# A change to a kernel

A Trainium2 kernel in raw Bass. Each change is traced through the code before it is run; then its result is given, and at the end why.

## The inputs

From the reference program:

~~~python
D_MODEL = 1024
BATCH = 1
SEQ = 256
DEPTH = 2
GRID_W = 64
CTX_LEN = 256
HEAD_DIM = 64
ATTN_SCALE = HEAD_DIM ** -0.5
NA_HEADS = 8
NA_WIDTH = NA_HEADS * HEAD_DIM
WIN_ROWS = 8
WIN_COLS = 16
QCOL_BLK = 16
KCOL_BAND = QCOL_BLK + WIN_COLS
POOL_WINDOWS = (2, 4, 8, 16)
POOL_GROUPS = 4
POOL_GW = 128
POOL_WIDTH = POOL_GROUPS * POOL_GW
SWA_HEADS = 8
SWA_KV_HEADS = 2
SWA_GROUP = SWA_HEADS // SWA_KV_HEADS
SWA_WIDTH = SWA_HEADS * HEAD_DIM
SWA_KV_WIDTH = SWA_KV_HEADS * HEAD_DIM
SWA_WINDOW = 128
SWA_BLK = 128
ROPE_THETA = 10000.0
ROPE_AXIS_DIM = HEAD_DIM // 2
N_BRANCHES = 3
BRANCH_W = 512
IN_DIM = 3 * NA_WIDTH + POOL_WIDTH + SWA_WIDTH + 2 * SWA_KV_WIDTH + N_BRANCHES * D_MODEL
N_GROUPS = 4
EXP_PER_GROUP = 8
N_EXPERTS = N_GROUPS * EXP_PER_GROUP
TOP_K = 2
D_EXPERT = 512
MOE_BLK = 128
N_MOD = 6
NORM_EPS = 1e-6
NEG_INF = -1e30
kernel_name = 'hybrid_natten_pool_swa_hmoe_dit'
_drawn_inputs = setup_inputs
def setup_inputs(seed: int = 0) -> dict:
    key = jax.random.key(seed)
    ks = jax.random.split(key, 23)
    f32 = jnp.float32
    def nrm(k, shape, std):
        return jax.random.normal(k, shape, f32) * std
    D = D_MODEL
    return {
        'x': nrm(ks[0], (BATCH, SEQ, D), 1.0),
        'c': nrm(ks[1], (BATCH, D), 1.0),
        'ctx': nrm(ks[2], (BATCH, CTX_LEN, D), 1.0),
        'c_ctx': nrm(ks[3], (D,), 1.0),
        'w_mod': nrm(ks[4], (DEPTH, D, N_MOD * D), D ** -0.5),
        'b_mod': nrm(ks[5], (DEPTH, N_MOD * D), 0.02),
        'norm1_g': 1.0 + nrm(ks[6], (DEPTH, D), 0.02),
        'norm2_g': 1.0 + nrm(ks[7], (DEPTH, D), 0.02),
        'w_in': nrm(ks[8], (DEPTH, D, IN_DIM), D ** -0.5),
        'rpb_a': nrm(ks[9], (DEPTH, NA_HEADS, 2 * WIN_ROWS - 1, 2 * WIN_COLS - 1), 0.5),
        'w_pool': nrm(ks[10], (DEPTH, POOL_GROUPS, POOL_GW, POOL_GW), POOL_GW ** -0.5),
        'pool_scale': 1.0 + nrm(ks[11], (DEPTH, POOL_WIDTH), 0.1),
        'sink_c': nrm(ks[12], (DEPTH, SWA_HEADS), 1.0),
        'w_branch': nrm(ks[13], (DEPTH, N_BRANCHES, BRANCH_W, D), BRANCH_W ** -0.5),
        'w_out': nrm(ks[14], (DEPTH, D, D), D ** -0.5),
        'w_router_group': nrm(ks[15], (DEPTH, D, N_GROUPS), D ** -0.5),
        'b_router_group': nrm(ks[16], (DEPTH, N_GROUPS), 0.01),
        'w_router_expert': nrm(ks[17], (DEPTH, D, N_EXPERTS), D ** -0.5),
        'b_router_expert': nrm(ks[18], (DEPTH, N_EXPERTS), 0.01),
        'w_exp_gate': nrm(ks[19], (DEPTH, N_EXPERTS, D, D_EXPERT), D ** -0.5),
        'w_exp_up': nrm(ks[20], (DEPTH, N_EXPERTS, D, D_EXPERT), D ** -0.5),
        'w_exp_down': nrm(ks[21], (DEPTH, N_EXPERTS, D_EXPERT, D), D_EXPERT ** -0.5),
        'final_g': 1.0 + nrm(ks[22], (D,), 0.02),
    }
def setup_inputs(seed=0):
    import zlib
    import numpy as np
    out = dict(_drawn_inputs(seed))
    spreads = {}
    factors = {'sink_c': 8.0, 'b_router_expert': 4.341, 'final_g': 8.031, 'b_router_group': 2.904}
    for name, (base, spread) in spreads.items():
        noise = np.random.default_rng([zlib.crc32(name.encode()), seed]).standard_normal(out[name].shape)
        drawn = base * np.exp(spread * noise) if base else spread * noise
        out[name] = jnp.asarray(drawn.astype(out[name].dtype))
    for name, factor in factors.items():
        out[name] = (out[name] * factor).astype(out[name].dtype)
    return out
~~~

## The kernel

This version passes the check below. Parts that the changes do not touch are left out, as marked.

~~~python
from contextlib import ExitStack
import concourse.bass as bass
from concourse import mybir
F32 = mybir.dt.float32
F32R = mybir.dt.float32r
BF16 = mybir.dt.bfloat16
I32 = mybir.dt.int32
U32 = mybir.dt.uint32
ALU = mybir.AluOpType
ACT = mybir.ActivationFunctionType
AX = mybir.AxisListType.X
P = 128
D = 1024
KC = D // P
SEQ = 256
NTOK = 2 * SEQ
DEPTH = 2
HD = 64
SBUF_TOP = 229344
HEADS = 8
ROWS, GW = 4, 64
SCALE = HD ** -0.5
IN_TILES = 5888 // P
COLS = {"aq": 0, "ak": 4, "av": 8, "u": 12, "cq": 16, "ck": 20, "cv": 21, "g": 22}
N_MOD = 6
MB = 384
MOD_BLOCKS, MBC = N_MOD * D // MB, MB // P
FIRST_MODS = -(-2 * D // MB)
EPS = 1e-6
NEG = -1e30
RPB_REPEATS = GW + 1
NG, EPG = 4, 8
NE = NG * EPG
FE = 512
BLK = 64
HALF = BLK // 2
LATENT, CONTEXT = slice(0, SEQ), slice(SEQ, NTOK)
CONST_COLS = {"ident": 128, "rot": 128, "mean": 128, "cos": 256, "sin": 256, "colok": 64, "colneg": 64,
# ... lines 39 to 43 left out
NCONST = _at
class Signal:
    def __init__(self, sem, counts):
        self.sem, self.counts, self.n, self.seen = sem, counts, 0, {}
    def tick(self, *step, by=1):
        self.n += by
        self.seen[step] = self.n
        return by
    def at(self, *step):
        return self.counts[step] if self.counts else 1
def mixer_jobs(l):
# ... lines 55 to 93 left out
    if both:
        jobs += [("ys", 0, 3)] + [("ys", 1, k) for k in range(4)]
    return jobs
def hybrid_block(nc, t, out, counts=None):
    signals = {}
    y_rows = nc.dram_tensor("y_rows", (3 * NTOK + BLK, D), F32).ap()
    w_branch = t["w_branch"].rearrange("l b k n -> l (b k) n")
    ctx = ExitStack()
    with ctx:
        def sb(name, shape, dt=F32):
            return ctx.enter_context(nc.sbuf_tensor(name, shape, dt))
        def signal(name):
            s = Signal(ctx.enter_context(nc.semaphore(name)), counts and counts[name])
            signals[name] = s
            return s
        def placed(name, shape, at, dt=F32):
            return nc.alloc_sbuf_tensor_at(name, shape, dt, offset=at)
        MOE_AT = SBUF_TOP - 96 * 1024
        ARENA_AT = MOE_AT - 46 * 1024
        HT_AT = ARENA_AT - 4 * KC * NTOK
        WS_AT = HT_AT - 3 * 4 * D
        xt = sb("xt", [P, KC, NTOK])
        ht = placed("ht", [P, KC, NTOK], HT_AT)
        arena = placed("arena", [P, 46 * 256], ARENA_AT)
        moe = placed("moe", [P, 96 * 256], MOE_AT)
        ws = placed("ws", [P, 3, 8, P], WS_AT)
        aux = sb("aux", [P, 4, 512])
        mrow = sb("mrow", [P, 512])
        ident, rot, mean_w = sb("ident", [P, P]), sb("rot", [P, P]), sb("mean_w", [P, P])
        cos, sin = sb("cos", [P, SEQ]), sb("sin", [P, SEQ])
        colok, colneg = sb("colok", [P, GW]), sb("colneg", [P, GW])
        edge = sb("edge", [P, 4, 16])
# ... lines 126 to 142 left out
        ps = ctx.enter_context(nc.psum_tensor("ps", [P, 8, 512], F32))
        def part(base, kib, size, *dims, dt=F32):
            v = base[:, int(kib * 256):int((kib + size) * 256)]
            if dt is not F32:
                v = v.bitcast(dt)
            if len(dims) == 2:
                v = v.rearrange("p (a b) -> p a b", b=dims[1])
            if len(dims) == 3:
                v = v.rearrange("p (a b c) -> p a b c", b=dims[1], c=dims[2])
            return v
# ... lines 153 to 162 left out
        ysb = [part(arena, 40 + 2 * i, 2) for i in range(3)]
        sq_tile = [part(arena, 32 + 4 * i, 4, KC, P) for i in range(2)]
        yg = [[part(arena, 16 + 8 * i + 4 * k, 4) for k in range(2)] for i in range(2)]
        act_g = [aux[:, i, 0:256] for i in range(3)]
        r = part(arena, 16, 8)
        place1 = part(arena, 33, 1)[:, 0:4 * (NE + 2)].rearrange("p (t e) -> p t e", t=4)
        wgu = [moe[:, 48 * 256 * i:(48 * i + 32) * 256].rearrange("p (k g n) -> p k g n", k=KC, g=2) for i in range(2)]
        wd = [part(moe, 48 * i + 32, 16, 4, D) for i in range(2)]
        mw = [part(moe, 12 * i, 12, KC, MB) for i in range(2)]
        w_hi = placed("w_hi", [P, 2, KC, P], MOE_AT + 24 * 1024, F32R)
        w_lo = placed("w_lo", [P, 3, KC, P], WS_AT, F32R)
        ys_hi = placed("ys_hi", [P, 12, NTOK], MOE_AT, F32R)
        ys_lo = [placed(f"y{b}_lo", [P, 4, NTOK], ARENA_AT + kib * 1024, F32R) for b, kib in enumerate((0, 24, 32))]
        ht_hi = placed("ht_hi", [P, KC, NTOK], MOE_AT + 32 * 1024, F32R)
        ht_lo = placed("ht_lo", [P, KC, NTOK], HT_AT, F32R)
        mt_hi = placed("mt_hi", [P, KC, NTOK], MOE_AT + 48 * 1024, F32R)
        mt_lo = placed("mt_lo", [P, KC, NTOK], ARENA_AT + 8 * 1024, F32R)
# ... lines 180 to 189 left out
        aux_flat = aux[:, :, :].rearrange("p a b -> p (a b)")
        pad = [aux_flat[:, i * 544:(i + 1) * 544].rearrange("p (s n) -> p s n", s=2) for i in range(2)]
        bias = [aux[:, i, :].rearrange("p (q r k) -> p q r k", q=2, r=ROWS) for i in range(4)]
        tile_bank, score_bank = [ps[:, i, :] for i in range(2)], ps[:, 2:4, :]
        prob_bank = ps[:, 4:6, :].rearrange("p b (k q) -> p (b k) q", q=SEQ)
        pv_bank, misc = ps[:, 6, :], ps[:, 7, :]
        names = """ident_in mean_in consts_in rows_in_done vecs_in router_in swa_in wst0 wst1 wst2 mwt0 mwt1 bias0 bias1 bias2
            bias3 gu_in0 gu_in1 wd_in0 wd_in1 y_saved0 y_saved1 yo_saved yt_saved yg_got0 yg_got1 out_saved
            in_turned in_copied prep vec_ready cond_silu cond_turned cond_cols sq_done mean_done rstd_sqrt
            rstd_done norm_mul norm_add h_hi h_lo w_hi_set w_lo_set mt_hi_set mt_lo_set vt_done vt_copied
            tile_done tile_copied rope_done rope_out qk_done max_done exp_done scaled pt_done pt_copied_d
            pt_copied_a pv_done pv_copied modp_done modp_copied modt_done mod_summed mod_ready pooled
            pool_done pool_copied bias_ready gate_done gate_tanh ys_hi_set ys_lo_set branches_ab branch_done
            merged out_done added dchain achain pchain logits_t logits_copied logits_done hturn_done
            hrow_copied r_exp r_onehot r_pos r_exp_done routed pick_set picko_set dest_set xt_done xt_copied
            gu_done silu_done hid_done0 hid_done1 hidt_done hidt_copied down_done0 down_done1 y_copied0
            y_copied1 xto_done xto_copied guo_done siluo_done hido_done hidto_done hidto_copied downo_done
            yo_copied comb_half comb comb_turned comb_added fin_scaled fin_turned fin_copied""".split()
        g = {n: signal(n) for n in names}
        ws_in = [g[f"wst{i}"] for i in range(3)]
        mw_in = [g[f"mwt{i}"] for i in range(2)]
        bias_in = [g[f"bias{i}"] for i in range(4)]
        gu_in, wd_in = [g["gu_in0"], g["gu_in1"]], [g["wd_in0"], g["wd_in1"]]
        y_saved = [g["y_saved0"], g["y_saved1"]]
        yg_got = [g["yg_got0"], g["yg_got1"]]
        hid_done, down_done = [g["hid_done0"], g["hid_done1"]], [g["down_done0"], g["down_done1"]]
        y_copied = [g["y_copied0"], g["y_copied1"]]
        def width(l):
            return NTOK if l == 0 else SEQ
        def streams(l):
            return [(0, LATENT), (1, CONTEXT)] if l == 0 else [(0, LATENT)]
        def kt_of(kind, h):
            return (ck[HD * (h % 2):HD * (h % 2) + HD, h // 4, :] if kind == "c"
                    else ak[HD * (h % 2):HD * (h % 2) + HD, h // 2, :])
        def q_of(kind):
            return cq if kind == "c" else aq
        def v_of(kind, h, tile):
            return (cv[:, tile, HD * (h // 4):HD * (h // 4) + HD] if kind == "c"
                    else av[:, tile, HD * h:HD * h + HD])
        def stream_items(l):
            items, now, later = [], [], []
            for j in mixer_jobs(l):
                if j[0] == "qk":
                    items += now
                    now, later = later, []
                if j[0] == "tile":
                    a = COLS[j[1]] + j[2]
                    items.append((t["w_in"][l, :, a * P:(a + 1) * P].rearrange("(k p) n -> p k n", p=P), 8, j))
                    items += now
                    now = []
                if j[0] == "pool":
                    items.append((t["w_pool"][l].rearrange("g c e -> c g e"), 4, j))
                if j[0] == "modp":
                    later.append((None, 0, j))
            items += now + later
            for n in range(KC):
                a = COLS["g"] + 16 + n
                items.append((t["w_in"][l, :, a * P:(a + 1) * P].rearrange("(k p) n -> p k n", p=P), 8, ("g2", n)))
                for b0, m in ((0, 8), (8, 4)):
                    items.append((w_branch[l, b0 * P:(b0 + m) * P, n * P:(n + 1) * P].rearrange("(k p) n -> p k n", p=P),
                                  m, ("wb", b0, n)))
            for n in range(KC):
                items.append((t["w_out"][l, :, n * P:(n + 1) * P].rearrange("(k p) n -> p k n", p=P), 8, ("wo", n)))
            return items
        def plan_banks():
            order = [("in", c) for c in range(KC)]
            for l in range(DEPTH):
                for j in mixer_jobs(l):
                    if j[0] == "tile":
                        order.append((l,) + j[1:])
                    if j[0] == "pool":
                        order += [(l, "pool", gr) for gr in range(4)]
                order += [(l, "g2", n) for n in range(KC)] + [(l, "wo", n) for n in range(KC)]
            return {step: i % 2 for i, step in enumerate(order)}
        tile_banks = plan_banks()
        ws_slots, split_order = {}, []
        for l in range(DEPTH):
            for _, _, j in stream_items(l):
                if j[0] != "modp":
                    ws_slots[(l, j)] = len(ws_slots) % 3
                if j[0] in ("tile", "g2", "wo") or (j[0] == "wb" and l == 0):
                    split_order.append((l, j))
        split_at = {item: i for i, item in enumerate(split_order)}
        def ws_release(l, job):
            if job[0] == "tile":
                return g["tile_done"], (l, job[1], job[2])
            if job[0] == "pool":
                return g["pool_done"], (l, 3)
            if job[0] == "g2":
                return g["gate_done"], (l, job[1])
            if job[0] == "wb" and job[1] == 0 and l == 0:
                return g["branches_ab"], (l, job[2])
            if job[0] == "wb":
                return g["branch_done"], (l, job[2])
            return g["out_done"], (l, job[1])
        block = ctx.enter_context(nc.Block())
        @block.sync
        def _(sp):
            def const(name, dst):
                a, b = CONST_AT[name]
                sp.dma_start(dst, t["consts"][:, a:b]).then_inc(g["consts_in"].sem, g["consts_in"].tick(name, by=16))
            for i, (src, c) in enumerate((("x", 0), ("ctx", 2))):
                sp.dma_start(rows_in[:, c:c + 2, :], t[src][0].rearrange("(t p) d -> p t d", p=P)) \
                    .then_inc(g["rows_in_done"].sem, g["rows_in_done"].tick(i, by=16))
            a, b = CONST_AT["ident"]
            sp.dma_start(ident[:, :], t["consts"][:, a:b]).then_inc(g["ident_in"].sem, g["ident_in"].tick(by=16))
            a, b = CONST_AT["mean"]
            sp.dma_start(mean_w[:, :], t["consts"][:, a:b]).then_inc(g["mean_in"].sem, g["mean_in"].tick(by=16))
            sp.dma_start(vec_rows[0:96, 0, :], t["b_mod"].rearrange("l (a p) -> (l a) p", p=P)) \
                .then_inc(g["vecs_in"].sem, g["vecs_in"].tick(0, by=16))
            for i, (name, n) in enumerate((("norm1_g", 16), ("norm2_g", 16), ("final_g", 8), ("pool_scale", 8))):
                src = t[name].rearrange("(a p) -> a p", p=P) if name == "final_g" else t[name].rearrange("l (a p) -> (l a) p", p=P)
                at = (0, 16, 32, 40)[i]
                sp.dma_start(vec_rows[at:at + n, 1, :], src).then_inc(g["vecs_in"].sem, g["vecs_in"].tick(1 + i, by=16))
            sp.dma_start(cond_rows[0:1, :], t["c"]).then_inc(g["vecs_in"].sem, g["vecs_in"].tick(5, by=16))
            sp.dma_start(cond_rows[1:2, :], t["c_ctx"].rearrange("(a d) -> a d", a=1)) \
                .then_inc(g["vecs_in"].sem, g["vecs_in"].tick(6, by=16))
            sp.dma_start(sink[:, :, :].rearrange("p l h -> p (l h)"),
                         t["sink_c"].rearrange("l h -> (l h)").partition_broadcast(P)) \
                .then_inc(g["vecs_in"].sem, g["vecs_in"].tick(7, by=16))
            mods = []
            def load_mod(l, n):
                i = len(mods)
                mods.append((l, n))
                if i >= 2:
                    sp.wait_ge(g["modp_done"].sem, g["modp_done"].at(*mods[i - 2]))
                sp.dma_start(mw[i % 2], t["w_mod"][l, :, n * MB:(n + 1) * MB].rearrange("(k p) n -> p k n", p=P)) \
                    .then_inc(mw_in[i % 2].sem, mw_in[i % 2].tick(l, n, by=16))
            def load_expert(e_src, slot, pieces=range(6)):
                for i in pieces:
                    if i < 4:
                        ks = slice(4 * (i // 2), 4 * (i // 2) + 4)
                        w = (t["w_exp_gate"], t["w_exp_up"])[i % 2]
                        sp.dma_start(wgu[slot][:, ks, i % 2, :], e_src(w).rearrange("(k p) n -> p k n", p=P)[:, ks, :]) \
                            .then_inc(gu_in[slot].sem, 16)
                    else:
                        ks = slice(2 * (i - 4), 2 * (i - 4) + 2)
                        sp.dma_start(wd[slot][:, ks, :], e_src(t["w_exp_down"]).rearrange("(k p) n -> p k n", p=P)[:, ks, :]) \
                            .then_inc(wd_in[slot].sem, 16)
            for n in range(FIRST_MODS):
                load_mod(0, n)
            for name, dst in (("rot", rot), ("cos", cos), ("sin", sin), ("colok", colok),
                              ("colneg", colneg), ("small", small), ("slots1", slots1)):
                const(name, dst[:, :])
            const("edge", edge[:, :, :].rearrange("p a b -> p (a b)"))
            const("tri", arena[:, 0:P])
            held = []
            for l in range(DEPTH):
                for src, m, job in stream_items(l):
                    if job[0] == "modp":
                        load_mod(job[1], job[2])
                    else:
                        slot = len(held) % 3
                        if len(held) >= 3:
                            last, step = held[-3]
                            sp.wait_ge(last.sem, last.at(*step))
                        sp.dma_start(ws[:, slot, 0:m, :], src).then_inc(ws_in[slot].sem, ws_in[slot].tick(l, job, by=16))
                        held.append(ws_release(l, job))
                sp.wait_ge(g["out_done"].sem, g["out_done"].at(l, KC - 1))
                load_expert(lambda w: w[l, 0], 0)
                load_expert(lambda w: w[l, 1], 1)
                with sp.Fori(1, NE // 2) as i:
                    for slot in range(2):
                        def source(w):
                            return w[l, bass.ds(2 * i + slot, 1)].rearrange("a k n -> (a k) n")
                        sp.wait_ge(g["hidt_done"].sem, NE * l + 2 * i + slot - 1)
                        load_expert(source, slot, range(4))
                        sp.wait_ge(down_done[slot].sem, 16 * l + i)
                        load_expert(source, slot, range(4, 6))
            sp.wait_ge(g["fin_copied"].sem, g["fin_copied"].at(1))
            sp.wait_ge(g["prep"].sem, g["prep"].at("fin", 1))
            sp.dma_start(out[0].rearrange("(t p) d -> p t d", p=P), hr[:, 0:2, :]) \
                .then_inc(g["out_saved"].sem, g["out_saved"].tick(0, by=16))
            sp.wait_ge(g["out_saved"].sem, 16)
        @block.tensor
        def _(pe):
            free = {}
            def claim(bank):
                if bank in free:
                    s, step = free.pop(bank)
                    pe.wait_ge(s.sem, s.at(*step))
            def next_tile_bank(*step):
                claim(tile_banks[step])
                return tile_banks[step]
            def product(l, job, bank, cols, hi, lo, ready=None, rows=range(KC), hi_at=0):
                slot, w = ws_slots[(l, job)], w_hi[:, split_at[(l, job)] % 2]
                pe.wait_ge(g["w_lo_set"].sem, g["w_lo_set"].at(l, job))
                for i, k in enumerate(rows):
                    if ready:
                        pe.wait_ge(g[ready].sem, g[ready].at(l, k))
                    a_hi, a_lo = hi[:, hi_at + i, 0:cols], lo[:, i, 0:cols]
                    pe.matmul(ps[:, bank, 0:cols], w[:, k, :], a_hi, start=(i == 0), stop=False)
                    pe.matmul(ps[:, bank, 0:cols], w[:, k, :], a_lo, start=False, stop=False)
                    mm = pe.matmul(ps[:, bank, 0:cols], w_lo[:, slot, k, :], a_hi, start=False, stop=(k == rows[-1]))
                return mm
            def weights(l, job):
                slot = ws_slots[(l, job)]
                pe.wait_ge(ws_in[slot].sem, ws_in[slot].at(l, job))
                return ws[:, slot]
            pe.wait_ge(g["ident_in"].sem, 16)
            pe.wait_ge(g["rows_in_done"].sem, 32)
            for c in range(KC):
                bank = next_tile_bank("in", c)
# ... lines 393 to 395 left out
                free[bank] = (g["prep"], ("xt", c)) if c % 2 else (g["in_copied"], (c,))
            pe.wait_ge(g["vecs_in"].sem, 16 * 8)
            pe.transpose(misc[:, 0:96], vec_rows[0:96, 0, :], ident[0:96, 0:96])
            pe.transpose(misc[:, 96:144], vec_rows[0:48, 1, :], ident[0:48, 0:48])
# ... lines 400 to 406 left out
            def modp(l, n):
                i = n_mod[0]
                n_mod[0] += 1
                claim(7)
                pe.wait_ge(mw_in[i % 2].sem, mw_in[i % 2].at(l, n))
                for k in range(KC):
                    q = k % 4
                    mm = pe.matmul(misc[32 * q:32 * q + 32, 0:MB], cond[:, k, :], mw[i % 2][:, k, :], start=(k < 4), stop=(k >= 4))
                mm.then_inc(g["modp_done"].sem, g["modp_done"].tick(l, n))
                free[7] = (g["modp_copied"], (l, n))
            def modt(l, n):
                claim(7)
                for q in range(MBC):
                    mm = pe.transpose(misc[:, q * P:(q + 1) * P], mrow[:, q * P:(q + 1) * P], ident[:, :])
                mm.then_inc(g["modt_done"].sem, g["modt_done"].tick(l, n))
                free[7] = (g["mod_summed"], (l, n))
            def mean(l, which, c):
                w = width(l) if which != "n1" else NTOK
                if c == 0:
                    claim(6)
                pe.wait_ge(g["sq_done"].sem, g["sq_done"].at(l, which, c))
                pe.matmul(pv_bank[:, 0:w], mean_w[:, :], sq[c % 3][:, 0:w], start=(c == 0), stop=(c == KC - 1)) \
                    .then_inc(g["mean_done"].sem, g["mean_done"].tick(l, which, c))
                if c == KC - 1:
                    free[6] = (g["rstd_sqrt"], (l, which))
            pe.wait_ge(g["mean_in"].sem, 16)
            for c in range(KC):
                mean(0, "n1", c)
# ... lines 435 to 437 left out
            for l in range(DEPTH):
                w_all = width(l)
                if l == 0:
                    pe.wait_ge(g["consts_in"].sem, g["consts_in"].at("tri"))
                for j in mixer_jobs(l):
                    if j[0] == "tile":
# ... lines 444 to 537 left out
                    bank = next_tile_bank(l, "g2", n)
# ... lines 539 to 562 left out
                    bank = next_tile_bank(l, "wo", n)
# ... lines 564 to 569 left out
                mean(l, "n2", KC - 1)
                pe.wait_ge(g["router_in"].sem, g["router_in"].at(l, 3))
                claim(6)
                for k in range(KC):
# ... lines 574 to 602 left out
                def pick_x(dst_bank, picks, sem, chunks=range(KC)):
                    for c in chunks:
                        for tile in range(nt):
                            mm = pe.matmul(ps[:, dst_bank, c * BLK:(c + 1) * BLK], hr[:, tile, c * P:(c + 1) * P], picks[:, tile, :],
                                           start=(tile == 0), stop=(tile == nt - 1))
                    if chunks[-1] == KC - 1:
                        mm.then_inc(sem, 1)
                def gate_up(bank, xs, w, sem):
                    for k in range(KC):
                        for j in range(2):
                            mm = pe.matmul(ps[BLK * j:BLK * j + BLK, bank, :].rearrange("p (g n) -> p g n", g=2), xs[:, k, :],
                                           w[:, k, :, 256 * j:256 * j + 256], start=(k == 0), stop=(k == KC - 1))
                    mm.then_inc(sem, 1)
                def turn_h(bank, src, sem):
                    for c in range(2):
                        mm = pe.transpose(ps[:, bank, c * P:(c + 1) * P], src[:, c * P:(c + 1) * P], ident[:, :])
                    mm.then_inc(sem, 1)
                def down(bank, src, w, sem):
                    for k in range(4):
                        for j in range(2):
                            mm = pe.matmul(ps[BLK * j:BLK * j + BLK, bank, :], src[:, k % 2, BLK * (k // 2):BLK * (k // 2) + BLK],
                                           w[:, k, 512 * j:512 * j + 512], start=(k == 0), stop=(k == 3))
                    mm.then_inc(sem, 1)
# ... lines 626 to 666 left out
                def mean_tile(tile):
                    if tile == 0:
                        claim(6)
                    pe.wait_ge(g["sq_done"].sem, g["sq_done"].at(*after, tile))
                    for c in range(KC):
                        mm = pe.matmul(pv_bank[:, tile * P:(tile + 1) * P], mean_w[:, :], sq_tile[tile % 2][:, c, :],
                                       start=(c == 0), stop=(c == KC - 1))
                    mm.then_inc(g["mean_done"].sem, g["mean_done"].tick(*after, tile))
# ... lines 675 to 698 left out
        def _(act):
            def chain(ins):
                ins.then_inc(g["achain"].sem, g["achain"].tick())
                act.wait_ge(g["achain"].sem, g["achain"].n)
            for c in range(1, KC, 2):
                act.wait_ge(g["in_turned"].sem, g["in_turned"].at(c))
                nc.scalar.activation(xt[:, c, :], tile_bank[c % 2], ACT.Copy).then_inc(g["prep"].sem, g["prep"].tick("xt", c))
            act.wait_ge(g["vecs_in"].sem, 16 * 8)
            nc.scalar.activation(cond_rows[0:2, :], cond_rows[0:2, :], ACT.Silu).then_inc(g["cond_silu"].sem, g["cond_silu"].tick(0))
            def modp_copy(l, n):
                act.wait_ge(g["modp_done"].sem, g["modp_done"].at(l, n))
                prev = (l, n - 1) if n else (l - 1, MOD_BLOCKS - 1)
                if prev[0] >= 0:
                    act.wait_ge(g["modt_done"].sem, g["modt_done"].at(*prev))
                nc.scalar.activation(mrow[:, 0:MB], misc[:, 0:MB], ACT.Copy).then_inc(g["modp_copied"].sem, g["modp_copied"].tick(l, n))
            def squares(l, which):
                w = width(l) if which != "n1" else NTOK
# ... lines 716 to 726 left out
                root(l, which, KC - 1)
            def root(l, which, last):
                w = width(l) if which != "n1" else NTOK
                act.wait_ge(g["mean_done"].sem, g["mean_done"].at(l, which, last))
                nc.scalar.activation(rs[:, 0:w], pv_bank[:, 0:w], ACT.Sqrt, bias=eps[:, 0:1]) \
                    .then_inc(g["rstd_sqrt"].sem, g["rstd_sqrt"].tick(l, which))
            def round_weights(l, job, ahead=2):
                i = split_at[(l, job)] + ahead
                if i < len(split_order) and split_order[i][0] == l and (l == 0 or split_order[i][1] != ("g2", 1) or job[0] == "g2"):
                    round_item(i)
            def round_item(i):
                item = split_order[i]
                slot = ws_slots[item]
                act.wait_ge(ws_in[slot].sem, ws_in[slot].at(*item))
                if i >= 2:
                    last, step = ws_release(*split_order[i - 2])
                    act.wait_ge(last.sem, last.at(*step))
                m = 4 if item[1][:2] == ("wb", 8) else KC
                nc.scalar.activation(w_hi[:, i % 2, 0:m], ws[:, slot, 0:m, :], ACT.Copy) \
                    .then_inc(g["w_hi_set"].sem, g["w_hi_set"].tick(*item))
            def shift(l, which, first):
                for c in range(KC):
                    act.wait_ge(g["norm_mul"].sem, g["norm_mul"].at(l, which, c))
                    both = streams(0) if which == "n1" else streams(l)
                    for s, cols in both:
                        ins = nc.scalar.activation(ht[:, c, cols], ht[:, c, cols], ACT.Identity,
                                                   bias=modv[:, l, s, first + c:first + c + 1])
                    ins.then_inc(g["norm_add"].sem, g["norm_add"].tick(l, which, c))
                    if which == "n1":
                        act.wait_ge(g["norm_add"].sem, g["norm_add"].at(l, which, c))
                        nc.scalar.activation(ht_hi[:, c, :], ht[:, c, :], ACT.Copy) \
                            .then_inc(g["h_hi"].sem, g["h_hi"].tick(l, c))
            for l in range(DEPTH):
# ... lines 760 to 847 left out
                def round_merged(n):
                    act.wait_ge(g["merged"].sem, g["merged"].at(l, n))
                    nc.scalar.activation(mt_hi[:, n, 0:w_all], mt[:, n, 0:w_all], ACT.Copy) \
                        .then_inc(g["mt_hi_set"].sem, g["mt_hi_set"].tick(l, n))
# ... lines 852 to 855 left out
                    nc.scalar.activation(aux[:, n % 2, 0:w_all], ps[:, tile_banks[(l, "g2", n)], 0:w_all], ACT.Tanh, scale=0.5) \
# ... lines 857 to 881 left out
                for step in range(2):
                    act.wait_ge(g["r_exp"].sem, g["r_exp"].at(l, "in", step))
                    buf = r[:, 256:256 + 4 * nt] if step == 0 else r[:, 288:288 + nt]
                    nc.scalar.activation(buf, buf, ACT.Exp).then_inc(g["r_exp_done"].sem, g["r_exp_done"].tick(l, step))
                act.wait_ge(g["routed"].sem, g["routed"].at(l))
                nb = w_all // BLK
                def save_rows(src, row, signal, first=0, rows=BLK):
                    for j in range(2):
                        at = BLK * j + first
                        act.dma_start(y_rows[bass.ds(row, rows), j * 512:(j + 1) * 512], src[at:at + rows, :]) \
                            .then_inc(signal.sem, 16)
# ... lines 893 to 945 left out
                def square_tile(tile):
                    act.wait_ge(g["comb_added"].sem, g["comb_added"].at(l, tile))
                    if tile >= 2:
                        act.wait_ge(g["mean_done"].sem, g["mean_done"].at(*after, tile - 2))
                    nc.scalar.activation(sq_tile[tile % 2], xt[:, :, tile * P:(tile + 1) * P], ACT.Square) \
                        .then_inc(g["sq_done"].sem, g["sq_done"].tick(*after, tile))
# ... lines 952 to 966 left out
        def _(dve):
            v = nc.vector
            def chain(ins):
                ins.then_inc(g["dchain"].sem, g["dchain"].tick())
                dve.wait_ge(g["dchain"].sem, g["dchain"].n)
# ... lines 972 to 981 left out
            def mod_sum(l, n):
                dve.wait_ge(g["modt_done"].sem, g["modt_done"].at(l, n))
                cols = slice(MBC * n, MBC * n + MBC)
                v.tensor_reduce(modv[:, l, :, cols], misc[:, 0:MB].rearrange("p (q j r) -> p r q j", q=MBC, j=4)[:, 0:2], AX, ALU.add) \
                    .then_inc(g["mod_summed"].sem, g["mod_summed"].tick(l, n))
                dve.wait_ge(g["mod_summed"].sem, g["mod_summed"].at(l, n))
                bm = colv[:, 48 * l + MBC * n:48 * l + MBC * n + MBC].unsqueeze(1).broadcast_to([P, 2, MBC])
                v.tensor_tensor(modv[:, l, :, cols], modv[:, l, :, cols], bm, ALU.add) \
                    .then_inc(g["mod_ready"].sem, g["mod_ready"].tick(l, n))
            def leave_weights(l, job, ahead=2):
                i = split_at[(l, job)] + ahead
                if i < len(split_order) and split_order[i][0] == l and (l == 0 or split_order[i][1] != ("g2", 1) or job[0] == "g2"):
                    leave_item(i)
            def leave_item(i):
                item = split_order[i]
                dve.wait_ge(g["w_hi_set"].sem, g["w_hi_set"].at(*item))
                m = 4 if item[1][:2] == ("wb", 8) else KC
                v.tensor_tensor(w_lo[:, ws_slots[item], 0:m], ws[:, ws_slots[item], 0:m, :], w_hi[:, i % 2, 0:m].bitcast(F32),
                                ALU.subtract).then_inc(g["w_lo_set"].sem, g["w_lo_set"].tick(*item))
            def gains(l, norm):
                dve.wait_ge(g["mod_ready"].sem, g["mod_ready"].at(l, (MOD_BLOCKS if l or norm else FIRST_MODS) - 1))
                first = KC * (1 + 3 * norm)
                for s in range(2):
                    ins = v.scalar_tensor_tensor(gain[:, norm, s, :], modv[:, l, s, first:first + KC], 1.0,
                                                 colv[:, 96 + 16 * norm + KC * l:96 + 16 * norm + KC * (l + 1)], ALU.add, ALU.mult)
                if norm:
                    chain(v.tensor_scalar(half_gate[:, :, :], modv[:, l, :, 2 * KC:3 * KC], 0.5, None, ALU.mult))
                else:
                    chain(ins)
            def reciprocal_rms(l, which):
                w = width(l) if which != "n1" else NTOK
                dve.wait_ge(g["rstd_sqrt"].sem, g["rstd_sqrt"].at(l, which))
                v.reciprocal(rs[:, 0:w], rs[:, 0:w]).then_inc(g["rstd_done"].sem, g["rstd_done"].tick(l, which))
                dve.wait_ge(g["rstd_done"].sem, g["rstd_done"].at(l, which))
            def leave_h(l, c):
                dve.wait_ge(g["h_hi"].sem, g["h_hi"].at(l, c))
                v.tensor_tensor(ht_lo[:, c, :], ht[:, c, :], ht_hi[:, c, :].bitcast(F32), ALU.subtract) \
                    .then_inc(g["h_lo"].sem, g["h_lo"].tick(l, c))
# ... lines 1020 to 1038 left out
            for l in range(DEPTH):
# ... lines 1040 to 1047 left out
                if l == 0:
                    dve.wait_ge(g["consts_in"].sem, g["consts_in"].at("tri"))
                    chain(v.tensor_copy(tri_b[:, :], arena[:, 0:P]))
                last_tr = {}
                for j in mixer_jobs(l):
# ... lines 1053 to 1071 left out
                    elif j[0] == "qk":
# ... lines 1073 to 1076 left out
                        if s == "x" and h == 0:
                            if kind == "c":
                                dve.wait_ge(g["swa_in"].sem, g["swa_in"].at(l))
                                dve.wait_ge(g["rope_out"].sem, g["rope_out"].at(l, "cq", 3))
                        if kind == "a" and s == "x":
# ... lines 1082 to 1126 left out
                def leave_merged(n):
                    dve.wait_ge(g["mt_hi_set"].sem, g["mt_hi_set"].at(l, n))
                    v.tensor_tensor(mt_lo[:, n, 0:w_all], mt[:, n, 0:w_all], mt_hi[:, n, 0:w_all].bitcast(F32), ALU.subtract) \
                        .then_inc(g["mt_lo_set"].sem, g["mt_lo_set"].tick(l, n))
# ... lines 1131 to 1156 left out
                        ins = v.scalar_tensor_tensor(xt[:, n, cols], ps[:, tile_banks[(l, "wo", n)], cols], half_gate[:, s, n:n + 1],
                                                     xt[:, n, cols], ALU.mult, ALU.add)
# ... lines 1159 to 1165 left out
                def tmp(at, *dims):
                    a = r[:, at:at + dims[0] * (dims[1] if len(dims) > 1 else 1)]
                    return a.rearrange("p (a b) -> p a b", b=dims[1]) if len(dims) > 1 else a
                def spread(a, m):
                    return a.unsqueeze(2).broadcast_to([P, nt, m])
# ... lines 1171 to 1185 left out
                down4, down8 = small[:, 0:4], small[:, 4:12]
                dve.wait_ge(g["router_in"].sem, g["router_in"].at(l, 3))
                chain(v.tensor_tensor(lg, misc[:, 0:64 * nt].rearrange("p (t n) -> p t n", n=64)[:, :, 0:36],
                                      br[:, :].unsqueeze(1).broadcast_to([P, nt, 36]), ALU.add))
                def top_one_hot(values, best, score, order, top, out, m):
                    chain(v.tensor_reduce(best, values, AX, ALU.max))
                    chain(v.tensor_tensor(score, values, spread(best, m), ALU.is_ge))
                    chain(v.tensor_tensor(score, score, order.unsqueeze(1).broadcast_to([P, nt, m]), ALU.mult))
                    chain(v.tensor_reduce(top, score, AX, ALU.max))
                    chain(v.tensor_tensor(out, score, spread(top, m), ALU.is_equal))
# ... lines 1196 to 1220 left out
                def set_pick(i, e, first, signal):
                    v.tensor_tensor(pick[i][:, 0:nt, :], place1[:, 0:nt, bass.ds(e, 1)].broadcast_to([P, nt, BLK]),
                                    slots1[:, bass.ds(first, BLK)].unsqueeze(1).broadcast_to([P, nt, BLK]), ALU.is_equal) \
                        .then_inc(signal.sem, 1)
# ... lines 1225 to 1277 left out
                def add_tile(tile):
                    cols, s = slice(tile * P, (tile + 1) * P), tile // 2
                    dve.wait_ge(g["comb_turned"].sem, g["comb_turned"].at(l, tile))
                    for c in range(KC):
                        ins = v.scalar_tensor_tensor(xt[:, c, cols], ps[:, 2 + 2 * (tile % 2) + c // 4, (c % 4) * P:(c % 4 + 1) * P],
                                                     modv[:, l, s, 5 * KC + c:5 * KC + c + 1], xt[:, c, cols], ALU.mult, ALU.add)
                    ins.then_inc(g["comb_added"].sem, g["comb_added"].tick(l, tile))
# ... lines 1285 to 1298 left out
        def _(pool):
            q = nc.gpsimd
            def chain(ins):
                ins.then_inc(g["pchain"].sem, g["pchain"].tick())
                pool.wait_ge(g["pchain"].sem, g["pchain"].n)
            for l in range(DEPTH):
# ... lines 1305 to 1308 left out
                for i, (dst, src) in enumerate((
# ... lines 1310 to 1312 left out
                        (br[:, NG:], t["b_router_expert"][l].partition_broadcast(P)))):
                    pool.dma_start(dst, src).then_inc(g["router_in"].sem, g["router_in"].tick(l, i, by=16))
                pool.wait_ge(g["norm_mul"].sem, g["norm_mul"].at(l, "n1", KC - 1))
                a, b = CONST_AT["swa"]
                pool.dma_start(aux[:, 3, :], t["consts"][:, a:b]).then_inc(g["swa_in"].sem, g["swa_in"].tick(l, by=16))
                ns = w_all // SEQ
                uv = u.rearrange("p g (s n) -> p g s n", n=SEQ)
# ... lines 1320 to 1373 left out
def constants():
    import numpy as np
    c = np.zeros((P, NCONST), np.float32)
    def put(name, a):
        lo, hi = CONST_AT[name]
        a = np.asarray(a, np.float32).reshape(P, -1)
        c[:, lo:lo + a.shape[1]] = a
    p = np.arange(P)
    put("ident", np.eye(P))
    rot = np.zeros((P, P))
    for m in range(P):
        rot[m + 16 if m % 32 < 16 else m - 16, m] = -1.0 if m % 32 < 16 else 1.0
    put("rot", rot)
    put("mean", np.full((P, P), 1.0 / D))
    tok = np.arange(SEQ)
    inv = (np.float32(10000.0) ** (-np.arange(0, 32, 2, dtype=np.float32) / np.float32(32))).astype(np.float32)
    where = np.where((p % 64 < 32)[:, None], (tok // GW)[None, :], (tok % GW)[None, :]).astype(np.float32)
    ang = where * inv[p % 16][:, None]
    put("cos", np.cos(ang))
    put("sin", np.sin(ang))
    col = np.arange(GW)
    start = np.clip(col - 8, 0, GW - 16)
    ok = (col[None, :] >= start[:, None]) & (col[None, :] < start[:, None] + 16)
    ok = np.concatenate([ok, ok])
    put("colok", ok)
    put("colneg", np.where(ok, 0.0, NEG))
    edge = np.ones((4, 16))
    for g in range(4):
        w = 2 << g
        for i in range(8):
            edge[g, i] = w / min(w, i + w // 2)
            edge[g, 8 + i] = w / min(w, 8 - i + w // 2)
    put("edge", np.broadcast_to(edge.reshape(1, 64), (P, 64)))
    small = np.zeros((P, 32))
    small[:, 0:4] = 4 - np.arange(4)
    small[:, 4:12] = 8 - np.arange(8)
    put("small", small)
    key = np.arange(SEQ)
    put("swa", np.stack([np.where(np.abs(key[None, :] - (128 * q + p)[:, None]) <= 128, 0.0, NEG) for q in range(2)], 1))
    put("tri", p[:, None] < p[None, :])
    put("slots1", np.broadcast_to(1 + np.arange(512), (P, 512)))
    return c
_INS = ["x", "c", "ctx", "c_ctx", "w_mod", "b_mod", "norm1_g", "norm2_g", "w_in", "rpb_a", "w_pool", "pool_scale",
        "sink_c", "w_branch", "w_out", "w_router_group", "b_router_group", "w_router_expert", "b_router_expert",
        "w_exp_gate", "w_exp_up", "w_exp_down", "final_g"]
def kernel(**inputs):
    import numpy as _np
    import concourse.bacc as _bacc
    from concourse import mybir as _mybir
    from concourse.bass_utils import run_bass_kernel_spmd as _run
    arrays = {f"in_{n}_dram": _np.ascontiguousarray(inputs[n]) for n in _INS}
    arrays["in_rpb_a_dram"] = _np.tile(inputs["rpb_a"], (1, 1, 1, RPB_REPEATS))
    arrays["in_consts_dram"] = constants()
    def build(counts):
        nc = _bacc.Bacc("TRN2", target_bir_lowering=False, num_devices=1)
        t = {n[3:-5]: nc.dram_tensor(n, a.shape, _mybir.dt.from_np(a.dtype), kind="ExternalInput").ap() for n, a in arrays.items()}
        out = nc.dram_tensor("out_0_dram", (1, SEQ, D), F32, kind="ExternalOutput").ap()
        return nc, hybrid_block(nc, t, out, counts)
    _, counts = build(None)
    nc, _ = build(counts)
    r = _run(nc, [arrays], core_ids=[0])
    return r.results[0]["out_0_dram"]
~~~

## The check

Each version is built for the chip and then run in the instruction-level simulator with its race detector on. The run must end, and the outputs must be finite and agree with the reference within bounds. A version can fail by a data race, a semaphore race, a deadlock, NaN or inf, wrong values, a read of memory that it has not written, or a refusal by the build. The simulator fills memory that was never written with NaN and refuses most reads of bytes that still belong to an earlier tile. The race detector takes semaphore waits and drains, with what follows from them, as order. Queue order serves between TensorE's matmuls and transposes, except in the row-tile case below; on another engine it does not order a compute instruction's write after an earlier compute instruction's read, whatever the distance. It also counts as data races, when nothing orders them, two engines on one PSUM bank and 32-partition quadrant, reads included; two matmuls from different row tiles of one tiling mode into one bank and quadrant; and two Pool instructions in which different Q7 cores both read or both write the same 16 partitions, the cores being counted from each operand's start partition. A wait on an engine's compute instruction covers its earlier compute instructions. Most reads of SBUF or PSUM bytes last written under another tensor's name are refused, padding included.

## Change 1, to the kernel above

~~~diff
--- before.py
+++ after.py
@@ -26,6 +26,8 @@
 MB = 384
 MOD_BLOCKS, MBC = N_MOD * D // MB, MB // P
 FIRST_MODS = -(-2 * D // MB)
+WEIGHT_SLOTS = 6
+DMA_SCRATCH = 4096
 EPS = 1e-6
 NEG = -1e30
 RPB_REPEATS = GW + 1
@@ -97,7 +99,6 @@
 def hybrid_block(nc, t, out, counts=None):
     signals = {}
     y_rows = nc.dram_tensor("y_rows", (3 * NTOK + BLK, D), F32).ap()
-    w_branch = t["w_branch"].rearrange("l b k n -> l (b k) n")
     ctx = ExitStack()
     with ctx:
         def sb(name, shape, dt=F32):
@@ -111,12 +112,12 @@
         MOE_AT = SBUF_TOP - 96 * 1024
         ARENA_AT = MOE_AT - 46 * 1024
         HT_AT = ARENA_AT - 4 * KC * NTOK
-        WS_AT = HT_AT - 3 * 4 * D
+        WS_AT = HT_AT - WEIGHT_SLOTS * 4 * D
         xt = sb("xt", [P, KC, NTOK])
         ht = placed("ht", [P, KC, NTOK], HT_AT)
         arena = placed("arena", [P, 46 * 256], ARENA_AT)
         moe = placed("moe", [P, 96 * 256], MOE_AT)
-        ws = placed("ws", [P, 3, 8, P], WS_AT)
+        ws = placed("ws", [P, WEIGHT_SLOTS, 8, P], WS_AT)
         aux = sb("aux", [P, 4, 512])
         mrow = sb("mrow", [P, 512])
         ident, rot, mean_w = sb("ident", [P, P]), sb("rot", [P, P]), sb("mean_w", [P, P])
@@ -166,11 +167,11 @@
         act_g = [aux[:, i, 0:256] for i in range(3)]
         r = part(arena, 16, 8)
         place1 = part(arena, 33, 1)[:, 0:4 * (NE + 2)].rearrange("p (t e) -> p t e", t=4)
-        wgu = [moe[:, 48 * 256 * i:(48 * i + 32) * 256].rearrange("p (k g n) -> p k g n", k=KC, g=2) for i in range(2)]
+        wgu = [moe[:, 48 * 256 * i:(48 * i + 32) * 256].rearrange("p (k n) -> p k n", k=KC) for i in range(2)]
         wd = [part(moe, 48 * i + 32, 16, 4, D) for i in range(2)]
         mw = [part(moe, 12 * i, 12, KC, MB) for i in range(2)]
         w_hi = placed("w_hi", [P, 2, KC, P], MOE_AT + 24 * 1024, F32R)
-        w_lo = placed("w_lo", [P, 3, KC, P], WS_AT, F32R)
+        w_lo = placed("w_lo", [P, WEIGHT_SLOTS, KC, P], WS_AT, F32R)
         ys_hi = placed("ys_hi", [P, 12, NTOK], MOE_AT, F32R)
         ys_lo = [placed(f"y{b}_lo", [P, 4, NTOK], ARENA_AT + kib * 1024, F32R) for b, kib in enumerate((0, 24, 32))]
         ht_hi = placed("ht_hi", [P, KC, NTOK], MOE_AT + 32 * 1024, F32R)
@@ -193,7 +194,7 @@
         tile_bank, score_bank = [ps[:, i, :] for i in range(2)], ps[:, 2:4, :]
         prob_bank = ps[:, 4:6, :].rearrange("p b (k q) -> p (b k) q", q=SEQ)
         pv_bank, misc = ps[:, 6, :], ps[:, 7, :]
-        names = """ident_in mean_in consts_in rows_in_done vecs_in router_in swa_in wst0 wst1 wst2 mwt0 mwt1 bias0 bias1 bias2
+        names = """ident_in mean_in consts_in rows_in_done vecs_in router_in swa_in wst0 wst1 wst2 wst3 wst4 wst5 mwt0 mwt1 bias0 bias1 bias2
             bias3 gu_in0 gu_in1 wd_in0 wd_in1 y_saved0 y_saved1 yo_saved yt_saved yg_got0 yg_got1 out_saved
             in_turned in_copied prep vec_ready cond_silu cond_turned cond_cols sq_done mean_done rstd_sqrt
             rstd_done norm_mul norm_add h_hi h_lo w_hi_set w_lo_set mt_hi_set mt_lo_set vt_done vt_copied
@@ -206,7 +207,7 @@
             y_copied1 xto_done xto_copied guo_done siluo_done hido_done hidto_done hidto_copied downo_done
             yo_copied comb_half comb comb_turned comb_added fin_scaled fin_turned fin_copied""".split()
         g = {n: signal(n) for n in names}
-        ws_in = [g[f"wst{i}"] for i in range(3)]
+        ws_in = [g[f"wst{i}"] for i in range(WEIGHT_SLOTS)]
         mw_in = [g[f"mwt{i}"] for i in range(2)]
         bias_in = [g[f"bias{i}"] for i in range(4)]
         gu_in, wd_in = [g["gu_in0"], g["gu_in1"]], [g["wd_in0"], g["wd_in1"]]
@@ -234,22 +235,21 @@
                     now, later = later, []
                 if j[0] == "tile":
                     a = COLS[j[1]] + j[2]
-                    items.append((t["w_in"][l, :, a * P:(a + 1) * P].rearrange("(k p) n -> p k n", p=P), 8, j))
+                    items.append((t["w_in"][l, a], 8, j))
                     items += now
                     now = []
                 if j[0] == "pool":
-                    items.append((t["w_pool"][l].rearrange("g c e -> c g e"), 4, j))
+                    items.append((t["w_pool"][l], 4, j))
                 if j[0] == "modp":
                     later.append((None, 0, j))
             items += now + later
             for n in range(KC):
                 a = COLS["g"] + 16 + n
-                items.append((t["w_in"][l, :, a * P:(a + 1) * P].rearrange("(k p) n -> p k n", p=P), 8, ("g2", n)))
+                items.append((t["w_in"][l, a], 8, ("g2", n)))
                 for b0, m in ((0, 8), (8, 4)):
-                    items.append((w_branch[l, b0 * P:(b0 + m) * P, n * P:(n + 1) * P].rearrange("(k p) n -> p k n", p=P),
-                                  m, ("wb", b0, n)))
+                    items.append((t["w_branch"][l, n, :, b0:b0 + m, :], m, ("wb", b0, n)))
             for n in range(KC):
-                items.append((t["w_out"][l, :, n * P:(n + 1) * P].rearrange("(k p) n -> p k n", p=P), 8, ("wo", n)))
+                items.append((t["w_out"][l, n], 8, ("wo", n)))
             return items
         def plan_banks():
             order = [("in", c) for c in range(KC)]
@@ -266,7 +266,7 @@
         for l in range(DEPTH):
             for _, _, j in stream_items(l):
                 if j[0] != "modp":
-                    ws_slots[(l, j)] = len(ws_slots) % 3
+                    ws_slots[(l, j)] = len(ws_slots) % WEIGHT_SLOTS
                 if j[0] in ("tile", "g2", "wo") or (j[0] == "wb" and l == 0):
                     split_order.append((l, j))
         split_at = {item: i for i, item in enumerate(split_order)}
@@ -313,18 +313,17 @@
                 mods.append((l, n))
                 if i >= 2:
                     sp.wait_ge(g["modp_done"].sem, g["modp_done"].at(*mods[i - 2]))
-                sp.dma_start(mw[i % 2], t["w_mod"][l, :, n * MB:(n + 1) * MB].rearrange("(k p) n -> p k n", p=P)) \
+                sp.dma_start(mw[i % 2], t["w_mod"][l, n]) \
                     .then_inc(mw_in[i % 2].sem, mw_in[i % 2].tick(l, n, by=16))
             def load_expert(e_src, slot, pieces=range(6)):
                 for i in pieces:
                     if i < 4:
-                        ks = slice(4 * (i // 2), 4 * (i // 2) + 4)
-                        w = (t["w_exp_gate"], t["w_exp_up"])[i % 2]
-                        sp.dma_start(wgu[slot][:, ks, i % 2, :], e_src(w).rearrange("(k p) n -> p k n", p=P)[:, ks, :]) \
+                        ks = slice(2 * i, 2 * i + 2)
+                        sp.dma_start(wgu[slot][:, ks], e_src(t["w_exp_gate_up"])[:, ks]) \
                             .then_inc(gu_in[slot].sem, 16)
                     else:
                         ks = slice(2 * (i - 4), 2 * (i - 4) + 2)
-                        sp.dma_start(wd[slot][:, ks, :], e_src(t["w_exp_down"]).rearrange("(k p) n -> p k n", p=P)[:, ks, :]) \
+                        sp.dma_start(wd[slot][:, ks, :], e_src(t["w_exp_down"])[:, ks, :]) \
                             .then_inc(wd_in[slot].sem, 16)
             for n in range(FIRST_MODS):
                 load_mod(0, n)
@@ -339,9 +338,9 @@
                     if job[0] == "modp":
                         load_mod(job[1], job[2])
                     else:
-                        slot = len(held) % 3
-                        if len(held) >= 3:
-                            last, step = held[-3]
+                        slot = len(held) % WEIGHT_SLOTS
+                        if len(held) >= WEIGHT_SLOTS:
+                            last, step = held[-WEIGHT_SLOTS]
                             sp.wait_ge(last.sem, last.at(*step))
                         sp.dma_start(ws[:, slot, 0:m, :], src).then_inc(ws_in[slot].sem, ws_in[slot].tick(l, job, by=16))
                         held.append(ws_release(l, job))
@@ -351,7 +350,7 @@
                 with sp.Fori(1, NE // 2) as i:
                     for slot in range(2):
                         def source(w):
-                            return w[l, bass.ds(2 * i + slot, 1)].rearrange("a k n -> (a k) n")
+                            return w[l, bass.ds(2 * i + slot, 1)].rearrange("a p k n -> (a p) k n")
                         sp.wait_ge(g["hidt_done"].sem, NE * l + 2 * i + slot - 1)
                         load_expert(source, slot, range(4))
                         sp.wait_ge(down_done[slot].sem, 16 * l + i)
@@ -611,7 +610,7 @@
                     for k in range(KC):
                         for j in range(2):
                             mm = pe.matmul(ps[BLK * j:BLK * j + BLK, bank, :].rearrange("p (g n) -> p g n", g=2), xs[:, k, :],
-                                           w[:, k, :, 256 * j:256 * j + 256], start=(k == 0), stop=(k == KC - 1))
+                                           w[:, k, 512 * j:512 * j + 512].rearrange("p (g n) -> p g n", g=2), start=(k == 0), stop=(k == KC - 1))
                     mm.then_inc(sem, 1)
                 def turn_h(bank, src, sem):
                     for c in range(2):
@@ -1415,17 +1414,31 @@
     return c
 _INS = ["x", "c", "ctx", "c_ctx", "w_mod", "b_mod", "norm1_g", "norm2_g", "w_in", "rpb_a", "w_pool", "pool_scale",
         "sink_c", "w_branch", "w_out", "w_router_group", "b_router_group", "w_router_expert", "b_router_expert",
-        "w_exp_gate", "w_exp_up", "w_exp_down", "final_g"]
+        "w_exp_gate_up", "w_exp_down", "final_g"]
+def tiled(name, inputs):
+    import numpy as np
+    if name == "w_exp_gate_up":
+        gate, up = (np.asarray(inputs[n]).reshape(DEPTH, NE, KC, P, 2, 256) for n in ("w_exp_gate", "w_exp_up"))
+        return np.stack([gate, up], 5).transpose(0, 1, 3, 2, 4, 5, 6).reshape(DEPTH, NE, P, KC, 2 * FE)
+    a = np.asarray(inputs[name])
+    if name == "w_exp_down":
+        return a.reshape(DEPTH, NE, 4, P, D).transpose(0, 1, 3, 2, 4)
+    if name == "w_pool":
+        return a.transpose(0, 2, 1, 3)
+    if name in ("w_in", "w_branch", "w_out", "w_mod"):
+        n = MB if name == "w_mod" else P
+        return a.reshape(DEPTH, -1, P, a.shape[-1] // n, n).transpose(0, 3, 2, 1, 4)
+    return a
 def kernel(**inputs):
     import numpy as _np
     import concourse.bacc as _bacc
     from concourse import mybir as _mybir
     from concourse.bass_utils import run_bass_kernel_spmd as _run
-    arrays = {f"in_{n}_dram": _np.ascontiguousarray(inputs[n]) for n in _INS}
+    arrays = {f"in_{n}_dram": _np.ascontiguousarray(tiled(n, inputs)) for n in _INS}
     arrays["in_rpb_a_dram"] = _np.tile(inputs["rpb_a"], (1, 1, 1, RPB_REPEATS))
     arrays["in_consts_dram"] = constants()
     def build(counts):
-        nc = _bacc.Bacc("TRN2", target_bir_lowering=False, num_devices=1)
+        nc = _bacc.Bacc("TRN2", target_bir_lowering=False, num_devices=1, dynamic_dma_scratch_size=DMA_SCRATCH)
         t = {n[3:-5]: nc.dram_tensor(n, a.shape, _mybir.dt.from_np(a.dtype), kind="ExternalInput").ap() for n, a in arrays.items()}
         out = nc.dram_tensor("out_0_dram", (1, SEQ, D), F32, kind="ExternalOutput").ap()
         return nc, hybrid_block(nc, t, out, counts)
~~~

### Trace

Step 1. The hunks in order.
- New constants: WEIGHT_SLOTS = 6, DMA_SCRATCH = 4096.
- The flat `w_branch` view goes.
- `WS_AT` drops from `HT_AT - 12288` to `HT_AT - 24576`; `ws` and `w_lo` have six slots.
- `wgu` becomes [P, 8, 1024].
- Semaphores wst3..wst5 are added; `ws_in` has six entries.
- `stream_items` takes pretiled sources; `ws_slots`, `slot` and `held[-...]` go modulo 6.
- `load_mod` and `load_expert` read pretiled DRAM; gate and up come as one tensor, two k per piece.
- `source` rearranges "a p k n".
- `gate_up` slices 512 columns and splits them into (g n).
- On the host: `tiled`, a shorter `_INS`, and `dynamic_dma_scratch_size`.

Step 2. Does the larger ring fit? Placed tensors take 96 + 46 + 16 + 24 = 182 KiB = 186368 bytes, so `WS_AT` = 229344 - 186368 = 42976. Before it was 55264, a drop of 12288. The printed `sb` tensors are xt 16384, aux 8192, mrow 2048, three of 512 (1536), cos and sin 2048, colok and colneg 512, edge 256: 30976 bytes. Lines 126 to 142 hold more. With a 4096 scratch below them, 42976 - 4096 - 30976 = 7904, so at most 7904 bytes remain for those lines. With the 16 KiB carveout that the Trainium skill's SBUF page gives, the earlier version had at most 55264 - 16384 - 30976 = 7904. The budgets are equal to the byte. The placed tensors run to 229344 both times, so a carveout at the top would already have met them.

Step 3. Is a 4096-byte scratch enough for the Pool queue? The Trainium skill's hang page warns of too many descriptors for the carveout. A printed Pool load is `aux[:, 3, :]`, 128 rows, or 8 descriptors per engine. Even 1024 short runs would be 64 per engine, at 16 bytes 1 KiB. The weight streams all go out on `sp`, which needs no such ring. Some Pool DMAs are in left-out lines (load_bias may be among them), so a small doubt remains.

Step 4. The host layouts, `reshape(DEPTH, -1, P, cols // n, n).transpose(0, 3, 2, 1, 4)`:
- w_in (2, 1024, 5888) becomes [2, 8, 128, 46, 128], then [2, 46, 128, 8, 128]. `t["w_in"][l, a]` is [p, k, n]; the largest a is 22 + 16 + 7 = 45, within 46.
- w_branch (2, 3, 512, 1024) has 1536 rows: [2, 8, 128, 12, 128]. `[l, n, :, 0:8, :]` and `[l, n, :, 8:12, :]` are the old row blocks.
- w_out becomes [2, 8, 128, 8, 128].
- w_mod with n = 384 becomes [2, 16, 128, 8, 384]; MOD_BLOCKS = 16 and `mw` is [P, 8, 384].
- w_pool transposed (0, 2, 1, 3) is [l, c, g, e], the old "g c e -> c g e".
- w_exp_down is [2, 32, 128, 4, 1024], matching `wd` [P, 4, 1024].
Each element keeps its former place in SBUF.

Step 5. Gate and up. Each reshapes to [2, 32, 8, 128, 2, 256] with axes l e k p j n. `np.stack(..., 5)` puts g between j and n. The transpose gives l e p k j g n, flattened to 1024 columns with index 512j + 256g + n. `gate_up` reads `w[:, k, 512 * j:512 * j + 512]` as (g n): g = 0 is gate columns 256j..256j+255, g = 1 the same of up. Before, `w[:, k, :, 256 * j:...]` named the same values. The moving operand is 512 wide, one bank, and the output is untouched. j = 1, k = 7 ends at column 1024, inside the row. `wgu` covers 32 * 256 = 8192 words = 8 x 1024.

Step 6. The pieces. i = 0..3 give k slices 0:2, 2:4, 4:6, 6:8, so all eight are filled, with four increments of 16, the old count of 64 per expert. Could the PE start after some of the pieces? `gate_up` contains no wait, so its caller needs the whole tile as before; the caller's wait is in a left-out line, which is unchanged. For the down part i = 4, 5 give 0:2 and 2:4.

Step 7. The dynamic source. `w[l, bass.ds(2 * i + slot, 1)]` on a five-dimensional tensor leaves [1, p, k, n], and "(a p) k n" merges a size-1 dim. `[:, ks]` is [128, 2, 1024], equal to `wgu[slot][:, ks]`. First trip i = 1: experts 2 and 3; last i = 15: 30 and 31. The waits `hidt_done >= NE * l + 2 * i + slot - 1` and `down_done >= 16 * l + i` stay. Partitions are still dim 0 on the SBUF side, and rows are contiguous 8 KiB.

Step 8. Ring reuse. Loads 0..5 go out with no wait to slots 0..5. Load 6 targets slot 0 and waits on `held[-6]`, which is held[0], the release of load 0. Slot 0's earlier users are the ACT rounding, the DVE in-place `w_lo` and the PE matmuls; `product` waits `w_lo_set`, which follows `w_hi_set`, so `tile_done` covers all three. A middle case in layer 0: an item wb 0 is released by `branches_ab`, wb 8 by `branch_done`, g2 by `gate_done`, each looked up per job. At layer 1's start the first six loads wait on `out_done` (0, 2)..(0, 7), and SP already passed (0, 7). `ws_slots` counts the same non-modp items in the same order as `held`, so both modulos agree.

Step 9. Semaphores. Each slot has its own, and a slot's next increment follows its release. Thus a wait for 16k is met by k complete loads only, which fits the DMA page's one semaphore per in-flight slot. Three more names bring the list to about 150 against the 256 on the core, of which some are reserved.

Step 10. Does anything depend on SP having been held back by the third-last release? Only load_mod and the expert loads share this queue. `load_mod` has `modp_done` of mods[i - 2], which guards `mw[i % 2]` itself; both mw slots are written at the start without a gate, so an earlier load meets the same owner. Expert loads still follow `out_done` (l, 7). mixer_jobs is partly left out, so exact modp positions are unseen, but stream order is unchanged and every ring wait is weaker, which adds no cycle.

Step 11. Names. `w_lo` and `ws` start at the same WS_AT with equal 4096-byte slots. DMA writes `ws`, ACT and DVE read `ws`, DVE writes `w_lo`, PE reads `w_lo`; layer 1's unsplit wb items and pool items read `ws` just loaded, 0:m. The m = 4 item is read only over four k by rows. No stale name is read.

Step 12. No fault is found. The riskiest new access is the write of ws slot 0 by load 6, closed by `last, step = held[-WEIGHT_SLOTS]` with its wait. Next comes the space claim, closed by 12288 bytes taken and 12288 given back. What remains is the reduced Pool scratch and unseen tensor placements. The forecast is a pass.

Verdict before the run: it passes the check (chance of passing: 88 in 100).

### Result

The version passed the check. It also gave the right result on a Trainium2 chip.

## Why change 1 passed

A near version failed with a data race:

~~~text
RaceCondition: Single-core race (core 0)
WRITE(ws_52) without proper synchronization with prior op READ(ident) which is PE instruction #94, but this WRITE is only synchronized with PE instructions through #91. The current op is SDMA packets on HWDGE queue of SP (qSPDynamicHW) engines 0,1,2,3,4,5,6,7,8,9,10,11,12,13,14,15 (#27 on engine 0).
Prior Instruction I-682 :  PE Matmult out=[dt.float32@ps_set+3840:[[4096, 128], [1, 128]]] in=[dt.float32@ident_set:[[128, 128], [1, 128]], dt.float32@mrow_set+256:[[512, 128], [1, 128]]] start_tensor_calc=True stop_tensor_calc=True is_transpose=True tile_size=(128, 128) tile_position=(0, 0)  update:S[modt_done]++1
[cut]
~~~

From that version to this one (the hunks that bear on the fault; 8 others are left out):

~~~diff
--- before.py
+++ after.py
@@ -28,4 +28,5 @@
 FIRST_MODS = -(-2 * D // MB)
 WEIGHT_SLOTS = 6
+DMA_SCRATCH = 4096
 EPS = 1e-6
 NEG = -1e30
@@ -1423,9 +1435,9 @@
     from concourse import mybir as _mybir
     from concourse.bass_utils import run_bass_kernel_spmd as _run
-    arrays = {f"in_{n}_dram": _np.ascontiguousarray(inputs[n]) for n in _INS}
+    arrays = {f"in_{n}_dram": _np.ascontiguousarray(tiled(n, inputs)) for n in _INS}
     arrays["in_rpb_a_dram"] = _np.tile(inputs["rpb_a"], (1, 1, 1, RPB_REPEATS))
     arrays["in_consts_dram"] = constants()
     def build(counts):
-        nc = _bacc.Bacc("TRN2", target_bir_lowering=False, num_devices=1)
+        nc = _bacc.Bacc("TRN2", target_bir_lowering=False, num_devices=1, dynamic_dma_scratch_size=DMA_SCRATCH)
         t = {n[3:-5]: nc.dram_tensor(n, a.shape, _mybir.dt.from_np(a.dtype), kind="ExternalInput").ap() for n, a in arrays.items()}
         out = nc.dram_tensor("out_0_dram", (1, SEQ, D), F32, kind="ExternalOutput").ap()
~~~

The easiest place to break was the SBUF floor. `placed` puts `ws` at a fixed offset, and nothing in the printed code compares it with what `sb` hands out. Six slots lower `WS_AT` from 55264 to 42976, which is 12288 bytes.

The near version already had `WEIGHT_SLOTS = 6` but neither `DMA_SCRATCH` nor `dynamic_dma_scratch_size=DMA_SCRATCH`. With the 16 KiB carveout of the Trainium skill's SBUF page at the bottom (inferred placement), xt, aux and mrow end at 16384 + 16384 + 8192 + 2048 = 43008 at the earliest. That is at least 32 bytes past `WS_AT`, and `ident` would start at 43008 or a little above, inside ws slot 0 (42976 to 47071).

The message names exactly that pair: an SP-queue `WRITE(ws_52)` against `READ(ident)` by the transpose in `modt`. No ring wait protects `ident` from this write: load 0 goes into slot 0 without one, and `ws_release` is chosen only by the users of the weights. The only other printed difference, `tiled(n, inputs)`, changes the layout of the host arrays and does not move `ident`. The eight left-out hunks are marked as not bearing on the fault.

A 4096-byte scratch returns the 12288 bytes: the printed `sb` tensors then end at 4096 + 30976 = 35072 at the earliest, leaving at most 7904 for the left-out ones, as before. The deciding rule, that the two address ranges must be disjoint, comes from the code. The message shows them touching, and the carveout size comes from the skill page.

The trace in hindsight. Step 2 decided it: 12288 bytes taken and 12288 given back.

Step 9 is false in "bring the list to about 150": the list holds 123 names before the change and 126 after, still under the 256 on the core, of which some are reserved. Step 10 is false in "Only load_mod and the expert loads share this queue": the constant loads and the final `out` store are also on `sp`.

Step 2 assumed that the scratch lies below the `sb` tensors; the near message makes that likely. The pass settles the doubts about the smaller Pool scratch and the unseen placements, and the stated chip run agrees. Steps 6 and 11 rested on left-out lines (the caller's wait in `gate_up`, and the `rows` given for the m = 4 item), as did steps 3 and 10 in part.

To carry over. When a tensor at a hand-computed offset grows downward in raw code, add up the bump-allocated tensors and the DMA scratch in bytes against its new start, and treat a changed scratch size as part of that sum.
